# A change to a kernel

A Trainium2 kernel in raw Bass. Each change is traced through the code before it is run; then its result is given, and at the end why.

## The inputs

From the reference program:

~~~python
D_MODEL = 1024
BATCH = 1
SEQ = 256
DEPTH = 1
POOL_WIDTH = D_MODEL // 2
POOL_WINDOWS = (2, 4, 8, 16)
POOL_GROUPS = len(POOL_WINDOWS)
POOL_GROUP_DIM = POOL_WIDTH // POOL_GROUPS
HEAD_DIM = 64
ATTN_WIDTH = D_MODEL - POOL_WIDTH
ATTN_HEADS = ATTN_WIDTH // HEAD_DIM
MIX_WIDTH = POOL_WIDTH + ATTN_WIDTH
MOBA_BLOCK = 256
MOBA_TOPK = 3
Q_CHUNK = 128
ROPE_THETA = 10000.0
MEM_LEN = 256
XATTN_HEADS = 4
XATTN_HEAD_DIM = D_MODEL // XATTN_HEADS
D_FF = 2816
CONV_WIDTH = 3
EPS = 1e-6
GRID_W = 64
CTX_LEN = 256
N_HEADS = 6
QK_NOPE_DIM = 128
QK_ROPE_DIM = 64
V_HEAD_DIM = 128
Q_LORA_RANK = 384
KV_LORA_RANK = 256
MLA_WIDTH = N_HEADS * V_HEAD_DIM
FOURIER_GROUPS = 4
FOURIER_GROUP_DIM = 64
FOURIER_WIDTH = FOURIER_GROUPS * FOURIER_GROUP_DIM
MIX_WIDTH_2 = MLA_WIDTH + FOURIER_WIDTH
IN_PROJ_WIDTH = FOURIER_WIDTH + Q_LORA_RANK + KV_LORA_RANK + QK_ROPE_DIM
ROPE_BASE = 10000.0
Q_BLOCK = 128
N_EXPERTS = 32
TOP_K = 4
D_FF_2 = 1024
SWIGLU_LIMIT = 7.0
RMS_EPS = 1e-6
def setup_inputs(seed=0):
    out = dict(first_inputs(seed))
    for name, value in second_inputs(seed + 1).items():
        if name != "x":
            out[name + "_2"] = value
    return out
def setup_inputs(seed=0):
    import zlib
    import numpy as np
    out = dict(_drawn_inputs(seed))
    spreads = {}
    factors = {'q_norm_g': 2.785,
     'norm_xattn_g': 3.32,
     'xq_norm_g': 3.2,
     'conv_b': 4.195,
     'b_mod_2': 2.775,
     'norm_attn_pre_2': 3.139,
     'norm_attn_post_2': 3.244,
     'norm_ffn_post_2': 5.172,
     'norm_q_lat_2': 7.01,
     'norm_kv_lat_2': 5.187,
     'b_router_2': 3.148,
     'b_gate_2': 8.0,
     'b_up_2': 8.0,
     'b_down_2': 8.0}
    for name, (base, spread) in spreads.items():
        noise = np.random.default_rng([zlib.crc32(name.encode()), seed]).standard_normal(out[name].shape)
        drawn = base * np.exp(spread * noise) if base else spread * noise
        out[name] = __import__('jax').numpy.asarray(drawn.astype(out[name].dtype))
    for name, factor in factors.items():
        out[name] = (out[name] * factor).astype(out[name].dtype)
    return out
~~~

## The kernel

This version passes the check below. Parts that the changes do not touch are left out, as marked.

~~~python
import concourse.bass as bass
import numpy as np
from concourse import mybir
from contextlib import ExitStack
D, T, P = 1024, 256, 128
DC = D // P
RING = 12
TILES = 16
HEADS, HEAD = 8, 64
XHEADS, XHEAD = 4, 256
FF = 2816
FF_CHUNKS = FF // P
LHEADS, NOPE, ROPE, VDIM = 6, 128, 64, 128
QLAT, KVLAT, FOUR = 384, 256, 256
# ... lines 15 to 18 left out
HALF = D // 2
EXTRA_MAX = T * TOPK // (SLOTS + 1)
EPS = 1e-6
LIMIT, ALPHA = 7.0, 1.702
UNPICKED = 16384.0
EXPERT_CHUNKS = ITEM_CHUNKS * EXPERTS
# ... lines 25 to 43 stand in the diff
    + ["a00", "a01"]
    + [n for h in range(LHEADS) for n in
       ([f"a{h + 1}0", f"a{h + 1}1"] if h + 1 < LHEADS else []) + [f"at{h}0", f"at{h}1", f"ao{h}"]]
    + ["w2o0", "w2o1", "w2o2", "w2o3", "m_sum", "y_sum"]
    + ["rt", "ht0", "ht1", "ht2", "ht3", "rk", "gt"]
)
# ... lines 50 to 72 stand in the diff
                  ("before", 128)):
    TABLE[_name] = (sum(n for _, n in TABLE.values()), _n)
TABLE_N = sum(n for _, n in TABLE.values())
PARAM = {}
for _name, _n in (("mem_g", 8), ("mix_g", 8), ("xattn_g", 8), ("ffn_g", 8), ("apre", 8),
                  ("apost", 8), ("fpre", 8), ("fpost", 8), ("pool_scale", 4), ("q_g", 1),
                  ("k_g", 1), ("xq_g", 2), ("xk_g", 2), ("qlat_g", 3), ("kvlat_g", 2),
                  ("b_mod", 48), ("conv_w0", 44), ("conv_w1", 44), ("conv_w2", 44),
# ... lines 81 to 83 left out
def build_program(nc, x_in, mem_in, ctx_in, front_w, gate_w, up_w, down_w, table_in, param_in,
# ... lines 85 to 88 left out
    MUL, ADD, SUB = ALU.mult, ALU.add, ALU.subtract
    stack = ExitStack()
    with stack:
        def sb(name, shape, dtype=F32):
            return stack.enter_context(nc.sbuf_tensor(name, shape, dtype))
        def sem(name):
            return stack.enter_context(nc.semaphore(name))
        ring = sb("ring", [P, RING, TILES * P])
        X = sb("residual", [P, DC, T])
        H = sb("normed", [P, DC, T])
        CT = sb("context_slab", [P, DC, T])
        SQ = sb("squares", [P, DC, T])
        M = sb("memory_slab", [P, DC, T])
        KX = sb("cross_keys_slab", [P, DC, T])
        VX = sb("cross_values_slab", [P, DC, T])
        BIG = sb("big_slab", [P, 3 * DC, T])
        PR = sb("probs_slab", [P, 4, 512])
        PT = sb("probs_turned_slab", [P, DC, T])
        MIX = sb("mixed_slab", [P, DC, T])
# ... lines 108 to 110 left out
        mod = sb("mod", [P, 48, 2])
# ... lines 112 to 120 left out
        def param(name, i=0, n=None):
            at, size = PARAM[name]
            return par[:, at + i:at + i + (n or 1)]
        ident, ones = const("ident"), const("ones")
        QK, TMP, U, V = BIG[:, 0:8, :], BIG[:, 8:16, :], BIG[:, 16:20, :], BIG[:, 20:24, :]
        V1 = V.rearrange("p (t a) n -> p t (a n)", t=2)
# ... lines 127 to 132 stand in the diff
        KR = KX[:, 2:4, :].rearrange("p t n -> p (t n)")
        QR = KX[:, 4:7, :]
        KR_of = [UF.rearrange("p t n -> p (t n)"), KR]
        QN = CT[:, 0:6, :]
        KN = BIG[:, 0:12, :].rearrange("p (h t) n -> p h (t n)", h=LHEADS)
        V2 = BIG[:, 12:24, :].rearrange("p (t a) n -> p t (a n)", t=4)
# ... lines 139 to 146 left out
        XS = M[:, 0:4, :].rearrange("p a (b s) -> p (a b) s", s=2 * SLOTS)
# ... lines 148 to 151 left out
        GT = BIG[:, 8, :]
        PICK = BIG[:, 9, :].rearrange("p (t s) -> p t s", t=2)
        PICKG = BIG[:, 10, :].rearrange("p (t s) -> p t s", t=2)
        b_gate = BIG[:, 11, :].rearrange("p (e c) -> p e c", c=DC)
        b_up = BIG[:, 12, :].rearrange("p (e c) -> p e c", c=DC)
        b_down = BIG[0:EXPERTS, 13:17, :].rearrange("p a n -> p (a n)")
        gates_t = BIG[0:EXPERTS, 17, :]
        router_w = BIG[:, 18, :].rearrange("p (c e) -> p c e", c=DC)
        rb = BIG[:, 19, :]
# ... lines 161 to 165 left out
        rc = BIG[:, 20, :]
# ... lines 167 to 176 left out
        table_e = BIG[:, 21:23, :].rearrange("p a n -> p (a n)").rearrange("p (i e) -> p i e", i=16)
# ... lines 178 to 181 left out
        chunk_here = [sem(f"chunk_here{i}") for i in range(RING)]
        product_done = sem("product_done")
        evacuated = [sem(f"evacuated{i}") for i in range(4)]
        s_in = {n: sem(f"loaded_{n}") for n in
# ... lines 186 to 192 left out
        s_exp = sem("exp_ready")
        s_max = sem("scores_ready")
# ... lines 195 to 200 stand in the diff
        s_ff_silu = sem("ff_silu_done")
        s_ff_tap = sem("ff_tap_done")
# ... lines 203 to 230 left out
        def slot_bank(name):
            return bank[NUMBER[name] % 4]
        def full(eng, name):
            eng.wait_ge(product_done, NUMBER[name] + 1)
        def read(eng, name):
            eng.wait_ge(evacuated[NUMBER[name] % 4], NUMBER[name] // 4 + 1)
# ... lines 237 to 239 left out
        def bcast(ap, n):
            return ap.unsqueeze(2).broadcast_to([ap.shape[0], ap.shape[1], n])
# ... lines 242 to 245 left out
        ff_conv = [[BIG[:, 4 * h + i, :] for i in range(4)] for h in range(2)]
        ff_act = [BIG[:, 8 + i, :] for i in range(4)]
# ... lines 248 to 256 stand in the diff
                if q < 2:
                    sp.wait_ge(s_ff_up, q + 1)
                elif q == FF_STREAM - 1 or (q - 2) % 3 == 2:
                    sp.wait_ge(s_ff_down, (q - 2) // 3 + 1)
                else:
                    sp.wait_ge(s_ff_up, 2 + 2 * ((q - 2) // 3) + (q - 2) % 3 + 1)
            for n in range(FRONT):
                if n >= RING:
                    before = n - RING
                    if STREAM[before] is None:
                        ff_released(before - FF_FIRST)
                    else:
                        full(sp, STREAM[before])
                load(n)
            def load_part(w, e, c, at):
                sp.dma_start(ring[:, (FRONT + at) % RING, :], w[e, c])\
                    .then_inc(chunk_here[(FRONT + at) % RING], 16)
            for part, w in enumerate((gate_w, up_w)):
                for c in range(PART):
                    full(sp, STREAM[FRONT + PART * part + c - RING])
                    load_part(w, 0, c, PART * part + c)
            for part, (w, e) in enumerate(((gate_w, 1), (up_w, 1), (down_w, 0))):
                for c in range(PART):
                    at = PART * part + c
                    if at < RING - 2 * PART:
                        full(sp, STREAM[FRONT + 2 * PART + at - RING])
                    else:
                        sp.wait_ge(s_chunk, 2 * PART + at - RING + 1)
                    load_part(w, e, c, 2 * PART + at)
            with sp.Fori(2, EXPERTS) as e:
                for part, w in enumerate((gate_w, up_w, down_w)):
                    for c in range(PART):
                        sp.wait_ge(s_chunk, (e - 1) * ITEM_CHUNKS + (part * PART + c + 2 * PART + 1 - RING))
                        load_part(w, e - 1 if part == 2 else e, c, 2 * PART + PART * part + c)
            for c in range(PART):
                sp.wait_ge(s_chunk, EXPERT_CHUNKS - PART + c - RING + 1)
                load_part(down_w, EXPERTS - 1, c, 2 * PART + c)
            sp.wait_ge(s_router, 3)
            n = sp.value_load(n_extra[0:1, 0:1], min_val=0, max_val=EXTRA_MAX)
            with sp.If(n > 0):
                with sp.Fori(0, n) as i:
                    e = sp.value_load(extra_e[0:1, bass.ds(i, 1)], min_val=0, max_val=EXPERTS - 1)
                    for part, w in enumerate((gate_w, up_w, down_w)):
                        for c in range(PART):
                            at = PART * part + c
                            sp.wait_ge(s_chunk, i * ITEM_CHUNKS + (EXPERT_CHUNKS + at - RING + 1))
                            load_part(w, e, c, at)
            sp.wait_ge(s_final, 1)
            sp.dma_start(out, H[:, :, :]).then_inc(s_out, 16)
            sp.wait_ge(s_out, 16)
        @block.gpsimd
        def _(pool):
            pool.dma_start(tab[:, :], table_in).then_inc(s_in["tab"], 16)
            pool.dma_start(CT[:, :, :], ctx_in).then_inc(s_in["ctx"], 16)
            pool.dma_start(pool_w, pool_w_in).then_inc(s_in["pool"], 16)
            full(pool, "co3")
            pool.dma_start(DFT[:, 0:5, :], dft_in[:, 0:5, :]).then_inc(s_in["dft"], 16)
            pool.dma_start(DFT[:, 6:8, :], dft_in[:, 5:7, :]).then_inc(s_in["dft"], 16)
            pool.dma_start(DFT[:, 5, :], fourier_w_in).then_inc(s_in["dft"], 16)
            full(pool, f"ao{LHEADS - 1}")
            pool.dma_start(b_gate, b_gate_in).then_inc(s_in["moe_tables"], 16)
            pool.dma_start(b_up, b_up_in).then_inc(s_in["moe_tables"], 16)
            pool.dma_start(b_down, b_down_in).then_inc(s_in["moe_tables"], 16)
            pool.dma_start(router_w, router_w_in).then_inc(s_in["wr"], 16)
            pool.dma_start(router_b, router_b_in.partition_broadcast(P)).then_inc(s_in["wr"], 16)
            pool.wait_ge(s_in["wr"], 32)
            pool.wait_ge(s_in["moe_tables"], 48)
        @block.tensor
        def _(pe):
            turn = [0]
            def begin(name):
                assert PRODUCTS[turn[0]] == name, (PRODUCTS[turn[0]], name)
                if turn[0] >= 4:
                    read(pe, PRODUCTS[turn[0] - 4])
                turn[0] += 1
                return slot_bank(name)
            def end(mm):
                mm.then_inc(product_done, 1)
            opened = set()
            def tile(n, width=1):
                c, t = divmod(n, TILES)
                if c not in opened:
                    pe.wait_ge(chunk_here[c % RING], 16 * (c // RING + 1))
                    opened.add(c)
                return ring[:, c % RING, t * P:(t + width) * P]
            def project(name, first, k_chunks, moving, m_chunks=2, width=T):
                o = begin(name)
                for m in range(m_chunks):
                    for k in range(k_chunks):
                        mm = pe.matmul(o[:, m * width:(m + 1) * width], tile(first + m * k_chunks + k),
                                       moving(k), start=(k == 0), stop=(k == k_chunks - 1))
                end(mm)
            def sum_squares(name, chunks, ready, of=SQ):
                pe.wait_ge(s_sq, ready)
                o = begin(name)
# ... lines 352 to 371 stand in the diff
                for j in range(2):
                    project(f"{w}{j}", (FIRST_CHUNK[w] + j) * TILES, DC, h_of)
            for t in range(2):
                o = begin(f"v{t}")
                for k in range(DC):
                    mm = pe.matmul(o[:, :], H[:, k, t * P:(t + 1) * P],
                                   tile(FIRST_CHUNK["v"] * TILES + 4 * k, 4),
                                   start=(k == 0), stop=(k == DC - 1))
                end(mm)
            for i, name in enumerate(("qs0", "qs1", "ks0", "ks1")):
                pe.wait_ge(s_sq, 4 + i)
                o = begin(name)
                end(pe.matmul(o[:, :], const("blocks"), SQ[:, 2 * i:2 * i + 2, :], start=True, stop=True))
            pe.wait_ge(s_pooled, 1)
            pe.wait_ge(s_in["pool"], 16)
            for j in range(2):
                o = begin(f"pm{j}")
                for g in range(2):
                    mm = pe.matmul(o[:, g * T:(g + 1) * T], pool_w[:, 2 * j + g, :],
                                   MIX[:, 4 + 2 * j + g, :], start=True, stop=True)
                end(mm)
            pe.wait_ge(s_h, 2)
            for j in range(4):
                project(f"kx{j}", (FIRST_CHUNK["kx"] + j) * TILES, DC, lambda k: M[:, k, :])
            def head_sums(name, j, ready):
                pe.wait_ge(s_sq, ready)
                o = begin(name)
# ... lines 399 to 402 left out
                end(mm)
            head_sums("kxs0", 0, 9)
            head_sums("kxs1", 1, 11)
            for i, name in enumerate(("qr0", "qr1", "kr0", "kr1")):
# ... lines 407 to 418 stand in the diff
                if h == 0:
                    pe.wait_ge(s_rot, 4)
                o = begin(f"s{h}")
# ... lines 422 to 424 left out
                end(pe.matmul(o[:, P:P + T], q[:, P:T], k, start=True, stop=True))
            def turn_probs(h):
                pe.wait_ge(s_soft, h + 1)
                o = begin(f"t{h}")
                p = PR[:, h % 4, :]
                pe.transpose(o[:, 0:P], p[:, 0:P], ident)
                pe.transpose(o[:, P:2 * P], p[:, P:2 * P], ident)
                end(pe.transpose(o[:, 2 * P:3 * P], p[:, 2 * P:3 * P], ident))
            def attend(j):
                o = begin(f"o{j}")
# ... lines 435 to 443 left out
                    mm = pe.matmul(to[:, P:T], V1[:, 1, h * HEAD:(h + 1) * HEAD],
                                   PTu[:, h % 4, T:T + P], start=False, stop=True)
# ... lines 446 to 475 stand in the diff
                for t in range(2):
                    for c in range(2):
# ... lines 478 to 484 stand in the diff
                for m in range(2):
                    for t in range(2):
# ... lines 487 to 492 stand in the diff
                for d in range(2):
                    for m in range(2):
# ... lines 495 to 497 left out
                end(mm)
            for h in range(XHEADS):
                read(pe, f"co{h}")
            for j in range(4):
                project(f"xo{j}", (FIRST_CHUNK["xo"] + j) * TILES, DC, lambda k: MIX[:, k, :])
            sum_squares("f_sum", DC, 17)
            def ff_chunk(q):
                c = FF_FIRST + q
                return c % RING, 16 * (c // RING + 1)
            def ff_up(f, slot, here, first):
                pe.wait_ge(chunk_here[slot], here)
                if not first:
                    pe.wait_ge(s_ff_conv, f - 3)
                return ring[:, slot, :]
            def ff_up_matmuls(bank_at, w, ):
                for half in range(2):
                    for k in range(DC):
                        mm = pe.matmul(bank[bank_at][:, half * T:(half + 1) * T],
                                       w[:, (half * DC + k) * P:(half * DC + k + 1) * P],
                                       H[:, k, :], start=(k == 0), stop=(k == DC - 1))
                mm.then_inc(s_ff_up, 1)
            def ff_down_matmuls(s_parity, w, first):
                for i in range(2):
                    for m in range(DC):
                        mm = pe.matmul(ff_total[m // 2][:, (m % 2) * T:(m % 2 + 1) * T],
                                       w[:, (i * DC + m) * P:(i * DC + m + 1) * P],
                                       ff_act[2 * s_parity + i],
                                       start=(first and i == 0 and m % 2 == 0), stop=True,
# ... lines 526 to 533 left out
            def ff_pair(s, k, turns, first=False, early=False):
# ... lines 535 to 541 left out
                ff_down_matmuls((k - 1) % 2, ring[:, slot, :], first)
            ff_pair(1, 1, 0, first=True, early=True)
            with pe.Fori(0, 2) as r:
                for k in range(2, 6):
                    ff_pair(r * 4 + k, k, r)
            ff_pair(10, 10, 0)
            slot, here = ff_chunk(FF_STREAM - 1)
# ... lines 549 to 555 stand in the diff
            project("cro", in2 + 16, DC, lambda k: CT[:, k, :], m_chunks=1)
            sum_squares("n_sum", DC, 18)
            pe.wait_ge(s_h, 15)
            project("xkv", in2, DC, h_of)
            project("xrq", in2 + 16, DC, h_of)
            project("xql", in2 + 32, DC, h_of)
            project("xfo", in2 + 48, DC, h_of)
            pe.wait_ge(s_sq, 19)
            o = begin("kvs")
# ... lines 565 to 567 left out
            end(mm)
            o = begin("qls")
            for c in range(3):
                mm = pe.matmul(o[:, 0:T], ones, SQ[:, 4 + c, :], start=(c == 0), stop=(c == 2))
            end(mm)
            o = begin("kro")
            read(pe, "xrq")
            end(pe.matmul(o[:, 0:T], const("turn2"), KR[:, 0:T], start=True, stop=True))
            pe.wait_ge(s_in["dft"], 48)
            read(pe, "xfo")
            for t in range(2):
                o = begin(f"fa{t}")
# ... lines 580 to 582 left out
                end(mm)
            o = begin("fb")
# ... lines 585 to 594 left out
            end(mm)
            o = begin("fw")
# ... lines 597 to 601 left out
            up2 = FIRST_CHUNK["up2"] * TILES
# ... lines 603 to 659 left out
            pe.wait_ge(s_in["wr"], 32)
# ... lines 661 to 688 left out
            pe.wait_ge(s_in["moe_tables"], 48)
# ... lines 690 to 705 left out
            def expert_product(to, tokens, chunks, first, turns):
                for c in chunks:
                    n = FRONT + first + c
                    pe.wait_ge(chunk_here[n % RING], turns * 16 + 16 * (n // RING + 1))
# ... lines 710 to 814 left out
        def _(act):
            n_act, n_sq, n_exp, n_root = [0], [0], [0], [0]
            def step(ins):
                ins.then_inc(s_act, 1)
                n_act[0] += 1
                act.wait_ge(s_act, n_act[0])
            def squares(out_, in_):
                act.activation(out_, in_, ACT.Square).then_inc(s_sq, 1)
                n_sq[0] += 1
                act.wait_ge(s_sq, n_sq[0])
            def root(name, out_, in_, scale):
                full(act, name)
                evac(act, act.activation(out_, in_, ACT.Sqrt, bias=eps[:, 0:1], scale=scale), name)
            def square_and_copy(name, sq, to, in_):
                full(act, name)
                squares(sq, in_)
                evac(act, act.activation(to, in_, ACT.Copy), name)
# ... lines 832 to 844 stand in the diff
            squares(SQ[:, :, :], CT[:, :, :])
            root("ctx_sum", ctx_rstd[:, :], slot_bank("ctx_sum")[:, 0:T], 1.0 / D)
            act.activation(param("c", 0, 16), param("c", 0, 16), ACT.Silu).then_inc(s_silu_c, 1)
# ... lines 848 to 850 left out
            for name in ("u0", "u1"):
                j = int(name[1])
                copy_out(name, U[:, 2 * j:2 * j + 2, :], pair(slot_bank(name)))
            for t in range(2):
                copy_out(f"v{t}", V1[:, t, :], slot_bank(f"v{t}")[:, :])
            for i, name in enumerate(("qs0", "qs1", "ks0", "ks1")):
                root(name, SQ[:, 2 * i:2 * i + 2, :], pair(slot_bank(name)), 1.0 / HEAD)
            for j in range(4):
                if j == 0:
                    act.wait_ge(s_h, 6)
                square_and_copy(f"kx{j}", SQ[:, 2 * j:2 * j + 2, :], KX[:, 2 * j:2 * j + 2, :],
# ... lines 862 to 868 stand in the diff
            def exps(ranges, unit, at, in_, scale, done=None):
                act.wait_ge(s_max, unit + 1)
# ... lines 871 to 880 left out
                else:
                    ins.then_inc(s_exp, 1)
# ... lines 883 to 892 stand in the diff
                copy_out(f"t{h}", PTu[:, h % 4, 0:3 * P], slot_bank(f"t{h}")[:, 0:3 * P])
            for j in (2, 3):
# ... lines 895 to 900 stand in the diff
                    act.wait_ge(s_h, 10)
                square_and_copy(f"xq{j}", SQ[:, 2 * j:2 * j + 2, :], QK[:, 2 * j:2 * j + 2, :],
                                pair(slot_bank(f"xq{j}")))
            for j in range(2):
                root(f"xqs{j}", SQ[:, 4 * j:4 * j + 2, :], pair(slot_bank(f"xqs{j}")), 1.0 / XHEAD)
# ... lines 906 to 911 stand in the diff
                copy_out(f"co{h}", MIX[:, 2 * h:2 * h + 2, :], pair(slot_bank(f"co{h}")))
            read(act, "xo3")
            squares(SQ[:, :, :], X[:, :, :])
            root("f_sum", SQ[:, 0, :], slot_bank("f_sum")[:, 0:T], 1.0 / D)
            def ff_base(f, b, at, first):
                act.wait_ge(s_ff_up, f + 1)
                if not first:
                    act.wait_ge(s_ff_act, f - 3)
                for half in range(2):
                    c0 = half * FF_CHUNKS
                    ins = act.activation(ff_conv[half][b], bank[b][:, half * T:(half + 1) * T],
                                         ACT.Identity, bias=par[:, bass.ds(PARAM["conv_b"][0] + c0 + f, 1)],
                                         scale=par[:, bass.ds(PARAM["conv_w2"][0] + c0 + f, 1)])
# ... lines 925 to 940 left out
            copy_out("ckv", KVL[:, :, T:2 * T], pair(slot_bank("ckv")))
            copy_out("cro", KR[:, T:2 * T], slot_bank("cro")[:, 0:T])
            act.wait_ge(s_h, 14)
            squares(SQ[:, :, :], X[:, :, :])
            root("n_sum", SQ[:, 0, :], slot_bank("n_sum")[:, 0:T], 1.0 / D)
            copy_out("xkv", KVL[:, :, 0:T], pair(slot_bank("xkv")))
            full(act, "xrq")
            step(act.activation(KR[:, 0:T], slot_bank("xrq")[:, 0:T], ACT.Copy))
            evac(act, act.activation(QL[:, 0, :], slot_bank("xrq")[:, T:2 * T], ACT.Copy), "xrq")
            copy_out("xql", QL[:, 1:3, :], pair(slot_bank("xql")))
            copy_out("xfo", UF[:, :, :], pair(slot_bank("xfo")))
            act.wait_ge(s_h, 15)
            step(act.activation(SQ[:, 4:7, :], QL, ACT.Square))
            squares(SQ[:, 0:4, :].rearrange("p (c t) n -> p c (t n)", c=2), KVL)
            root("kvs", SQ[:, 0:2, :], pair(slot_bank("kvs")), 1.0 / KVLAT)
            root("qls", SQ[:, 4, :], slot_bank("qls")[:, 0:T], 1.0 / QLAT)
# ... lines 957 to 1043 left out
            squares(SQ[:, :, :], MIX2)
            act.wait_ge(s_base, 2)
            act.activation(SQ[:, 0, :], bank_gate[:, 0:T], ACT.Sqrt, bias=eps[:, 0:1],
                           scale=1.0 / D).then_inc(s_root, 1)
        @block.vector
        def _(dve):
            n_dve, n_h, n_soft, n_rot = [0], [0], [0], [0]
            def step(ins, to=s_dve, n=n_dve):
                ins.then_inc(to, 1)
                n[0] += 1
                dve.wait_ge(to, n[0])
# ... lines 1055 to 1064 left out
            def add_products(names, stage=True):
                for j, name in enumerate(names):
# ... lines 1067 to 1079 stand in the diff
                    step(dve.scalar_tensor_tensor(out=gains[:, gain_at, :], in0=m, scalar=1.0,
                                                  in1=param(gain, 0, DC), op0=ADD, op1=MUL))
                else:
                    step(dve.tensor_tensor(gains[:, gain_at, :], m, param(gain, 0, DC), MUL))
            step(dve.memset(eps[:, :], EPS))
            dve.wait_ge(s_in["par"], 16)
            dve.wait_ge(s_in["tab"], 16)
            read(dve, "x_sum")
            step(dve.reciprocal(MIX[:, 0, :], MIX[:, 0, :]))
            dve.wait_ge(s_in["x"], 16)
            scale_all(H, X, lambda c: param("mix_g", c), MIX[:, 0, :], DC)
            read(dve, "mem_sum")
            step(dve.reciprocal(SQ[:, 0, :], SQ[:, 0, :]))
            dve.wait_ge(s_in["mem"], 16)
            scale_all(M, M, lambda c: param("mem_g", c), SQ[:, 0, :], DC)
            read(dve, "ctx_sum")
# ... lines 1096 to 1099 left out
            for src, dst, g, w in ((U, A, 0, 1), (A, B, 1, 2), (B, A, 2, 4), (A, B, 3, 8)):
                step(dve.tensor_copy(dst[:, g:4, 0:w], src[:, g:4, 0:w]))
                step(dve.tensor_tensor(dst[:, g:4, w:T], src[:, g:4, w:T], src[:, g:4, 0:T - w], ADD))
            for g in range(4):
                s = (A, B)[g % 2]
                inv = const("inverse")[:, 16 * g:16 * g + 16]
                pooled = MIX[:, 4 + g, :]
# ... lines 1107 to 1115 left out
            for i, name in enumerate(("qs0", "qs1", "ks0", "ks1")):
# ... lines 1117 to 1120 left out
                normed(dve.scalar_tensor_tensor(out=qk, in0=qk, scalar=param("q_g" if i < 2 else "k_g"),
                                                in1=rs, op0=MUL, op1=MUL))
            for j in range(2):
                full(dve, f"pm{j}")
                for g in range(2):
                    ins = dve.tensor_scalar(MIX[:, 2 * j + g, :],
                                            slot_bank(f"pm{j}")[:, g * T:(g + 1) * T],
                                            param("pool_scale", 2 * j + g), None, MUL)
# ... lines 1129 to 1131 left out
            def turn(name, to, tmp, cos, sin, chunks):
# ... lines 1133 to 1136 left out
                step(dve.tensor_tensor(to, to, tmp, ADD), s_rot, n_rot)
            def cross_norm(names, of, gain):
                for j, name in enumerate(names):
# ... lines 1140 to 1142 left out
                    for c in range(4):
                        a = of[:, 4 * j + c, :]
                        ins = dve.scalar_tensor_tensor(out=a, in0=a, scalar=param(gain, c % 2),
                                                       in1=SQ[:, 4 * j + c // 2, :], op0=MUL, op1=MUL)
                        if c < 3:
                            step(ins)
# ... lines 1149 to 1154 stand in the diff
                s = s[:, 0:len(ranges)]
                step(dve.reciprocal(s, s))
                for i, (a, b) in enumerate(ranges):
# ... lines 1158 to 1163 left out
            def causal_max(h):
                full(dve, f"s{h}")
                p = PR[:, h % 4, :]
                evac(dve, dve.scalar_tensor_tensor(out=p[:, 0:3 * P], in0=slot_bank(f"s{h}")[:, 0:3 * P],
                                                   scalar=HEAD ** -0.5, in1=const("causal"),
                                                   op0=MUL, op1=ADD), f"s{h}")
                step(dve.tensor_reduce(stats[:, 2 * h:2 * h + 1], p[:, 0:P], AX.X, ALU.max, negate=True))
                step(dve.tensor_reduce(stats[:, 2 * h + 1:2 * h + 2], p[:, P:3 * P], AX.X, ALU.max,
                                       negate=True), s_max, n_max)
            for h in range(4):
                causal_max(h)
# ... lines 1175 to 1187 stand in the diff
                step(dve.scalar_tensor_tensor(out=CT[:, c, :], in0=CT[:, c, :], scalar=gains[:, 1, c:c + 1],
                                              in1=ctx_rstd[:, :], op0=MUL, op1=MUL))
            for c in range(DC):
# ... lines 1191 to 1203 stand in the diff
                    step(dve.tensor_reduce(stats[:, 2 * (unit % 8) + i:2 * (unit % 8) + i + 1],
                                           slot_bank(name)[:, a:b], AX.X, ALU.max, negate=True))
                s = stats[:, 2 * (unit % 8):2 * (unit % 8) + len(ranges)]
                step(dve.tensor_scalar(s, s, scale, None, MUL), s_max, n_max)
            for h in range(XHEADS):
                raw_max(((0, T), (T, 2 * T)), HEADS + h, f"c{h}", XHEAD ** -0.5)
# ... lines 1210 to 1217 stand in the diff
            scale_all(H, X, lambda c: param("ffn_g", c), SQ[:, 0, :], DC)
            def ff_taps(f, b):
                dve.wait_ge(s_ff_base, f + 1)
                for half in range(2):
                    ps, to = bank[b][:, half * T:(half + 1) * T], ff_conv[half][b]
                    for back, taps in ((1, "conv_w1"), (2, "conv_w0")):
                        w = par[:, bass.ds(PARAM[taps][0] + half * FF_CHUNKS + f, 1)]
                        ins = dve.scalar_tensor_tensor(out=to[:, back:T], in0=ps[:, 0:T - back],
                                                       scalar=w, in1=to[:, back:T], op0=MUL, op1=ADD)
# ... lines 1227 to 1252 left out
            for j in range(4):
                ins = dve.tensor_tensor(X[:, 2 * j:2 * j + 2, :], pair(ff_total[j]),
                                        X[:, 2 * j:2 * j + 2, :], ADD)
# ... lines 1256 to 1263 stand in the diff
                scale_all(H, X, lambda c: gains[:, gain_at, c:c + 1], rs, DC, last=False)
                for c in range(DC):
                    ins = dve.tensor_scalar(H[:, c, :], H[:, c, :], mod[:, shift * DC + c, 0:1],
                                            None, ADD)
# ... lines 1268 to 1270 left out
            modulated("n_sum", SQ[:, 0, :], 0, 0)
# ... lines 1272 to 1274 left out
            for c in range(2):
                for t in range(2):
                    kv = KVL[:, c, t * T:(t + 1) * T]
                    ins = dve.scalar_tensor_tensor(out=kv, in0=kv, scalar=param("kvlat_g", c),
# ... lines 1279 to 1284 left out
            scale_all(QL, QL, lambda c: param("qlat_g", c), SQ[:, 4, :], 3)
            dve.wait_ge(s_in["dft"], 48)
# ... lines 1287 to 1316 left out
            dve.wait_ge(s_in["wr"], 32)
# ... lines 1318 to 1456 left out
            dve.tensor_tensor(H[:, :, :], X[:, :, :], MIX2, ADD).then_inc(s_final, 1)
# ... lines 1458 to 1470 left out
    half = HEAD // 2
# ... lines 1472 to 1508 left out
def stationary(w):
    k, m = w.shape
    return w.reshape(k // P, P, m // P, P).transpose(2, 0, 1, 3).reshape(-1, P, P)
def moving(w):
    k, m = w.shape
    return w.reshape(k // P, P, m // P, P).transpose(0, 2, 1, 3).reshape(-1, P, P)
def lay_out(i):
# ... lines 1516 to 1518 left out
    w_xkv, w_in2 = a["w_xkv"][0], a["w_in_2"][0]
    q_up = a["w_q_up_2"][0].reshape(QLAT, LHEADS, NOPE + ROPE)
# ... lines 1521 to 1530 stand in the diff
    for s in range(FF_CHUNKS // 2):
        tiles += [both(2 * s), both(2 * s + 1)]
        if s:
            tiles += [down[2 * s - 2], down[2 * s - 1]]
    tiles += [down[FF_CHUNKS - 2], down[FF_CHUNKS - 1]]
# ... lines 1536 to 1542 stand in the diff
              stationary(kv_up[:, :, :NOPE].reshape(KVLAT, -1)),
              stationary(q_up[:, :, :NOPE].reshape(QLAT, -1)),
              stationary(q_up[:, :, NOPE:].reshape(QLAT, -1)),
              np.zeros((13, P, P), f), stationary(a["w_out_2"][0])]
    front = np.concatenate(tiles).reshape(FRONT, TILES, P, P).transpose(0, 2, 1, 3)
    def experts(w):
        return w[0].reshape(EXPERTS, PART, 2, P, D).transpose(0, 1, 3, 2, 4)\
            .reshape(EXPERTS, PART, P, 2 * D)
    feature_major = lambda v: v.reshape(T, DC, P).transpose(2, 1, 0)
    columns = lambda v: v.reshape(-1, P).T
# ... lines 1553 to 1556 left out
    for name, source in (("mem_g", "norm_mem_g"), ("mix_g", "norm_mix_g"),
                         ("xattn_g", "norm_xattn_g"), ("ffn_g", "norm_ffn_g"),
                         ("apre", "norm_attn_pre_2"), ("apost", "norm_attn_post_2"),
                         ("fpre", "norm_ffn_pre_2"), ("fpost", "norm_ffn_post_2"),
                         ("pool_scale", "pool_scale"), ("xq_g", "xq_norm_g"),
                         ("xk_g", "xk_norm_g"), ("qlat_g", "norm_q_lat_2"),
                         ("kvlat_g", "norm_kv_lat_2"), ("b_mod", "b_mod_2"), ("conv_b", "conv_b")):
# ... lines 1564 to 1568 left out
    put("c", np.stack([columns(a["c_2"][0]), columns(a["c_ctx_2"])], 2).reshape(P, 16))
# ... lines 1570 to 1575 left out
    per_expert = lambda b: b[0].reshape(EXPERTS, 2, 4, P).transpose(3, 0, 2, 1).reshape(P, EXPERTS, DC)
    return {
        "x": feature_major(a["x"][0]), "mem": feature_major(a["mem"][0]),
        "ctx": feature_major(a["ctx_2"][0]), "front_w": front.reshape(FRONT, P, TILES * P),
        "gate_w": experts(a["w_gate_2"]), "up_w": experts(a["w_up_2"]),
        "down_w": experts(a["w_down_2"]), "table": table, "param": par,
        "pool_w": a["pool_w"][0].transpose(1, 0, 2), "dft": dft,
        "fourier_w": four.reshape(P, T),
        "router_w": a["w_router_2"][0].reshape(DC, P, EXPERTS).transpose(1, 0, 2),
# ... lines 1585 to 1602 left out
~~~

## The check

Each version is built for the chip and then run in the instruction-level simulator with its race detector on. The run must end, and the outputs must be finite and agree with the reference within bounds. A version can fail by a data race, a semaphore race, a deadlock, NaN or inf, wrong values, a read of memory that it has not written, or a refusal by the build. The simulator fills memory that was never written with NaN and refuses most reads of bytes that still belong to an earlier tile.

## Change 1, to the kernel above

~~~diff
--- before.py
+++ after.py
@@ -25,19 +25,20 @@
 assert RING == ITEM_CHUNKS
 NEG = -1.0e30
 PRODUCTS = (
-    ["mem_sum", "x_sum", "ctx_sum"]
+    ["x_sum", "mem_sum", "ctx_sum"]
     + ["q0", "q1", "k0", "k1", "u0", "u1", "v0", "v1"]
     + ["qs0", "qs1", "ks0", "ks1", "pm0", "pm1"]
     + ["kx0", "kx1", "kx2", "kx3", "kxs0", "kxs1"]
     + ["qr0", "qr1", "kr0", "kr1"]
-    + ["vx00", "vx01", "vx10", "vx11"]
-    + ["s0", "s1", "s2", "s3", "mod0", "t0", "t1", "t2", "t3", "s4", "s5", "s6", "s7", "mod1"]
-    + ["o0", "o1", "t4", "t5", "t6", "t7", "o2", "o3"]
-    + ["wo0", "wo1", "wo2", "wo3", "mod2", "xn_sum"]
-    + ["xq0", "xq1", "xq2", "xq3", "xqs0", "xqs1", "mod3"]
-    + ["c0", "c1", "c2", "c3", "mod4", "ct0", "ct1", "ct2", "ct3", "co0", "co1", "co2", "co3"]
+    + ["s0", "s1", "s2", "s3", "vx00", "vx01", "t0", "t1", "t2", "t3", "s4", "s5", "s6", "s7"]
+    + ["mod0", "vx10", "vx11"]
+    + ["o0", "o1", "t4", "t5", "t6", "t7", "modt0", "o2", "o3"]
+    + ["wo0", "wo1", "wo2", "wo3", "mod1", "xn_sum", "modt1"]
+    + ["xq0", "xq1", "xq2", "xq3", "xqs0", "xqs1"]
+    + ["c0", "c1", "c2", "c3", "mod2", "ct0", "ct1", "ct2", "ct3", "modt2"]
+    + ["co0", "co1", "co2", "co3"]
     + ["xo0", "xo1", "xo2", "xo3", "f_sum"]
-    + ["mod5", "ckv", "cro", "n_sum", "xkv", "xrq", "xql", "xfo"]
+    + ["ckv", "cro", "n_sum", "xkv", "xrq", "xql", "xfo"]
     + ["kvs", "qls", "kro", "fa0", "fa1", "fb", "fw"]
     + ["va00", "va01", "va10", "va11", "va20", "va21", "va30", "va31"]
     + ["kn0", "kn1", "kn2", "kn3", "kn4", "kn5", "qn0", "qn1", "qn2", "qp0", "qp1", "qt0", "qt1"]
@@ -50,23 +51,24 @@
 NUMBER = {name: n for n, name in enumerate(PRODUCTS)}
 STREAM = (
     ["q0", "q1", "k0", "k1", "u0", "u1", "v1", "v1"]
-    + ["kx0", "kx1", "kx2", "kx3", "vx01", "vx01", "vx11", "vx11"]
-    + ["mod0"] * 4 + ["mod1"] * 4 + ["wo0", "wo1", "wo2", "wo3"] + ["mod2"] * 4
-    + ["xq0", "xq1", "xq2", "xq3"] + ["mod3"] * 4 + ["mod4"] * 4 + ["xo0", "xo1", "xo2", "xo3"]
+    + ["kx0", "kx1", "kx2", "kx3", "vx01", "vx01"] + ["mod0"] * 8 + ["vx11", "vx11"]
+    + ["wo0", "wo1", "wo2", "wo3"] + ["mod1"] * 8
+    + ["xq0", "xq1", "xq2", "xq3"] + ["mod2"] * 8 + ["xo0", "xo1", "xo2", "xo3"]
 )
 FF_FIRST = len(STREAM)
 FF_STREAM = 3 * (FF_CHUNKS // 2)
 STREAM += [None] * FF_STREAM
 FF_AFTER = len(STREAM)
 STREAM += (
-    ["mod5"] * 4 + ["xkv", "xrq", "xql", "xfo"]
+    ["xkv", "xrq", "xql", "xfo"]
     + ["kn1", "qn1", "qp0", "qp1"] + ["w2o0", "w2o1", "w2o2", "w2o3"]
 )
 FRONT = len(STREAM)
-FIRST_CHUNK = {"q": 0, "k": 2, "u": 4, "v": 6, "kx": 8, "vx": 12, "mod0": 16, "mod1": 20, "wo": 24,
-               "mod2": 28, "xq": 32, "mod3": 36, "mod4": 40, "xo": 44, "ff": FF_FIRST,
-               "mod5": FF_AFTER, "in2": FF_AFTER + 4, "up2": FF_AFTER + 8, "w2o": FF_AFTER + 12}
-assert FF_FIRST % RING == 0 and FF_FIRST == 48
+FIRST_CHUNK = {"q": 0, "k": 2, "u": 4, "v": 6, "kx": 8, "vx": 12, "mod0": 14, "vx1": 22, "wo": 24,
+               "mod1": 28, "xq": 36, "mod2": 40, "xo": 48, "ff": FF_FIRST,
+               "in2": FF_AFTER, "up2": FF_AFTER + 4, "w2o": FF_AFTER + 8}
+assert FF_FIRST == FIRST_CHUNK["xo"] + 4
+MOD_ROUNDS, MOD_N = 3, 2 * D
 TABLE = {}
 for _name, _n in (("causal", 384), ("ident", 128), ("ones", 128), ("blocks", 128), ("turn1", 128),
                   ("turn2", 128), ("cos1", 256), ("sin1", 256), ("inverse", 64), ("iota", 128),
@@ -127,6 +129,8 @@
         VXt = VX[:, :, :].rearrange("p (t a) n -> p t (a n)", t=2)
         PTu = PT[:, :, :].rearrange("p (h a) n -> p h (a n)", h=4)
         pool_w = PR[:, 0, :].rearrange("p (g d) -> p g d", g=4)
+        c_pad = BIG[:, 8, :].rearrange("p (c v) -> p c v", c=DC)
+        mod_n = BIG[:, 9:11, :].rearrange("p a n -> p (a n)")
         QL = M[:, 0:3, :]
         KVL = M[:, 3:7, :].rearrange("p (c t) n -> p c (t n)", c=2)
         UF = KX[:, 0:2, :]
@@ -195,6 +199,7 @@
         s_rot = sem("rotated_ready")
         s_pooled = sem("pooled_ready")
         s_silu_c = sem("silu_c_ready")
+        s_c_pad = sem("conditions_ready")
         s_ff_up = sem("ff_up_done")
         s_ff_base = sem("ff_conv_base")
         s_ff_conv = sem("ff_conv_done")
@@ -248,9 +253,9 @@
         block = stack.enter_context(nc.Block())
         @block.sync
         def _(sp):
+            sp.dma_start(X[:, :, :], x_in).then_inc(s_in["x"], 16)
             sp.dma_start(par[:, :], param_in).then_inc(s_in["par"], 16)
             sp.dma_start(M[:, :, :], mem_in).then_inc(s_in["mem"], 16)
-            sp.dma_start(X[:, :, :], x_in).then_inc(s_in["x"], 16)
             def load(n):
                 sp.dma_start(ring[:, n % RING, :], front_w[n]).then_inc(chunk_here[n % RING], 16)
             def ff_released(q):
@@ -352,20 +357,26 @@
                 for k in range(chunks):
                     mm = pe.matmul(o[:, 0:T], ones, of[:, k, :], start=(k == 0), stop=(k == chunks - 1))
                 end(mm)
-            def modulation(i):
-                o = begin(f"mod{i}")
-                if i == 0:
-                    pe.wait_ge(s_silu_c, 1)
-                for m in range(DC):
-                    for k in range(DC):
-                        mm = pe.matmul(o[:, 2 * m:2 * m + 2],
-                                       tile(FIRST_CHUNK[f"mod{i}"] * TILES + m * DC + k),
-                                       param("c", 2 * k, 2), start=(k == 0), stop=(k == DC - 1))
+            def modulation(r):
+                o = begin(f"mod{r}")
+                if r == 0:
+                    pe.wait_ge(s_c_pad, 1)
+                for k in range(DC):
+                    w = tile((FIRST_CHUNK[f"mod{r}"] + k) * TILES, TILES)
+                    for q in range(4):
+                        mm = pe.matmul(o[32 * q:32 * (q + 1), :], c_pad[:, k, :],
+                                       w[:, 512 * q:512 * (q + 1)], start=(k == 0), stop=(k == DC - 1))
+                end(mm)
+            def turn_modulation(r):
+                o = begin(f"modt{r}")
+                read(pe, f"mod{r}")
+                for j in range(4):
+                    mm = pe.transpose(o[:, j * P:(j + 1) * P], mod_n[:, j * P:(j + 1) * P], ident)
                 end(mm)
             h_of = lambda k: H[:, k, :]
             pe.wait_ge(s_in["tab"], 16)
-            sum_squares("mem_sum", DC, 1)
-            sum_squares("x_sum", DC, 2, H)
+            sum_squares("x_sum", DC, 1, H)
+            sum_squares("mem_sum", DC, 2)
             sum_squares("ctx_sum", DC, 3)
             pe.wait_ge(s_h, 1)
             for w in "qku":
@@ -407,12 +418,12 @@
                 pe.wait_ge(s_h, 3 + i)
                 o = begin(name)
                 end(pe.matmul(o[:, :], const("turn1"), QK[:, 2 * i:2 * i + 2, :], start=True, stop=True))
-            for half in range(2):
+            def cross_values(half):
+                first = FIRST_CHUNK["vx1" if half else "vx"] * TILES
                 for t in range(2):
                     o = begin(f"vx{half}{t}")
                     for k in range(DC):
-                        mm = pe.matmul(o[:, :], M[:, k, t * P:(t + 1) * P],
-                                       tile((FIRST_CHUNK["vx"] + 2 * half) * TILES + 4 * k, 4),
+                        mm = pe.matmul(o[:, :], M[:, k, t * P:(t + 1) * P], tile(first + 4 * k, 4),
                                        start=(k == 0), stop=(k == DC - 1))
                     end(mm)
             def scores(h):
@@ -446,30 +457,32 @@
                 end(mm)
             for h in range(4):
                 scores(h)
-            modulation(0)
+            cross_values(0)
             for h in range(4):
                 turn_probs(h)
             for h in range(4, 8):
                 scores(h)
-            modulation(1)
+            modulation(0)
+            cross_values(1)
             attend(0)
             attend(1)
             for h in range(4, 8):
                 turn_probs(h)
+            turn_modulation(0)
             attend(2)
             attend(3)
             read(pe, "o3")
             read(pe, "o2")
             for j in range(4):
                 project(f"wo{j}", (FIRST_CHUNK["wo"] + j) * TILES, DC, lambda k: MIX[:, k, :])
-            modulation(2)
+            modulation(1)
             sum_squares("xn_sum", DC, 12)
+            turn_modulation(1)
             pe.wait_ge(s_h, 10)
             for j in range(4):
                 project(f"xq{j}", (FIRST_CHUNK["xq"] + j) * TILES, DC, h_of)
             head_sums("xqs0", 0, 14)
             head_sums("xqs1", 1, 16)
-            modulation(3)
             for h in range(XHEADS):
                 pe.wait_ge(s_h, 11 + h // 2)
                 o = begin(f"c{h}")
@@ -478,7 +491,7 @@
                         mm = pe.matmul(o[:, t * T:(t + 1) * T], QK[:, 2 * h + c, t * P:(t + 1) * P],
                                        KX[:, 2 * h + c, :], start=(c == 0), stop=(c == 1))
                 end(mm)
-            modulation(4)
+            modulation(2)
             for h in range(XHEADS):
                 pe.wait_ge(s_soft, HEADS + h + 1)
                 o = begin(f"ct{h}")
@@ -487,6 +500,7 @@
                         mm = pe.transpose(o[:, m * T + t * P:m * T + (t + 1) * P],
                                           PR[:, h, t * T + m * P:t * T + (m + 1) * P], ident)
                 end(mm)
+            turn_modulation(2)
             for h in range(XHEADS):
                 o = begin(f"co{h}")
                 read(pe, f"ct{h}")
@@ -549,7 +563,6 @@
             pe.wait_ge(chunk_here[slot], here)
             pe.wait_ge(s_ff_act, FF_CHUNKS)
             ff_down_matmuls(0, ring[:, slot, :], False)
-            modulation(5)
             in2 = FIRST_CHUNK["in2"] * TILES
             pe.wait_ge(s_h, 9)
             project("ckv", in2, DC, lambda k: CT[:, k, :])
@@ -832,13 +845,13 @@
             def copy_out(name, to, in_):
                 full(act, name)
                 evac(act, act.activation(to, in_, ACT.Copy), name)
+            act.wait_ge(s_in["x"], 16)
+            squares(H[:, :, :], X[:, :, :])
             act.wait_ge(s_in["mem"], 16)
             squares(SQ[:, :, :], M[:, :, :])
-            act.wait_ge(s_in["x"], 16)
-            squares(H[:, :, :], X[:, :, :])
             act.wait_ge(s_dve, 1)
+            root("x_sum", MIX[:, 0, :], slot_bank("x_sum")[:, 0:T], 1.0 / D)
             root("mem_sum", SQ[:, 0, :], slot_bank("mem_sum")[:, 0:T], 1.0 / D)
-            root("x_sum", MIX[:, 0, :], slot_bank("x_sum")[:, 0:T], 1.0 / D)
             act.wait_ge(s_in["par"], 16)
             act.wait_ge(s_h, 2)
             act.wait_ge(s_in["ctx"], 16)
@@ -862,7 +875,7 @@
                                 pair(slot_bank(f"kx{j}")))
             for j in range(2):
                 root(f"kxs{j}", SQ[:, 4 * j:4 * j + 2, :], pair(slot_bank(f"kxs{j}")), 1.0 / XHEAD)
-            for half in range(2):
+            def cross_values(half):
                 for t in range(2):
                     copy_out(f"vx{half}{t}", VXt[:, t, half * 512:(half + 1) * 512],
                              slot_bank(f"vx{half}{t}")[:, :])
@@ -883,10 +896,13 @@
             halves = ((0, P), (P, P + T))
             for h in range(4):
                 exps(halves, h, h % 4, PR[:, h % 4, :], 1.0)
+            cross_values(0)
             for h in range(4):
                 copy_out(f"t{h}", PTu[:, h % 4, 0:3 * P], slot_bank(f"t{h}")[:, 0:3 * P])
             for h in range(4, 8):
                 exps(halves, h, h % 4, PR[:, h % 4, :], 1.0)
+            copy_out("mod0", mod_n, slot_bank("mod0")[:, :])
+            cross_values(1)
             for j in (0, 1):
                 copy_out(f"o{j}", MIX[:, 4 + j, :], slot_bank(f"o{j}")[:, 0:T])
             for h in range(4, 8):
@@ -895,6 +911,7 @@
                 copy_out(f"o{j}", MIX[:, 4 + j, :], slot_bank(f"o{j}")[:, 0:T])
             read(act, "wo3")
             squares(SQ[:, :, :], X[:, :, :])
+            copy_out("mod1", mod_n, slot_bank("mod1")[:, :])
             root("xn_sum", SQ[:, 0, :], slot_bank("xn_sum")[:, 0:T], 1.0 / D)
             for j in range(4):
                 if j == 0:
@@ -906,6 +923,7 @@
             for h in range(XHEADS):
                 exps(((0, T), (T, 2 * T)), HEADS + h, h, slot_bank(f"c{h}"), XHEAD ** -0.5,
                      done=f"c{h}")
+            copy_out("mod2", mod_n, slot_bank("mod2")[:, :])
             for h in range(XHEADS):
                 copy_out(f"ct{h}", PTu[:, h, :], slot_bank(f"ct{h}")[:, :])
             for h in range(XHEADS):
@@ -1067,13 +1085,13 @@
                     full(dve, name)
                     evac(dve, dve.tensor_tensor(X[:, 2 * j:2 * j + 2, :], pair(slot_bank(name)),
                                                 X[:, 2 * j:2 * j + 2, :], ADD), name)
-            def take_mod(i):
-                name = f"mod{i}"
+            def take_mod(r):
+                name, n = f"modt{r}", MOD_N // P
                 full(dve, name)
                 evac(dve, dve.tensor_tensor(
-                    mod[:, i * DC:(i + 1) * DC, :],
-                    slot_bank(name)[:, 0:2 * DC].rearrange("p (m v) -> p m v", v=2),
-                    bcast(param("b_mod", i * DC, DC), 2), ADD), name)
+                    mod[:, r * n:(r + 1) * n, :],
+                    slot_bank(name)[:, :].rearrange("p (m v) -> p m v", v=32)[:, :, 0:2],
+                    bcast(param("b_mod", r * n, n), 2), ADD), name)
             def fold(gain_at, gain, i, v, plus_one):
                 m = mod[:, i * DC:(i + 1) * DC, v]
                 if plus_one:
@@ -1149,6 +1167,10 @@
                     normed(ins)
             for i, name in enumerate(("qr0", "qr1", "kr0", "kr1")):
                 turn(name, QK[:, 2 * i:2 * i + 2, :], TMP[:, 0:2, :], const("cos1"), const("sin1"), 2)
+            step(dve.memset(c_pad, 0.0))
+            dve.wait_ge(s_silu_c, 1)
+            dve.tensor_copy(c_pad[:, :, 0:2], param("c", 0, 16).rearrange("p (c v) -> p c v", v=2))\
+                .then_inc(s_c_pad, 1)
             cross_norm(("kxs0", "kxs1"), KX, "xk_g")
             def normalise(ranges, unit, at):
                 s = stats[:, 32 + 2 * (unit % 8):34 + 2 * (unit % 8)]
@@ -1175,13 +1197,12 @@
             for h in range(4):
                 dve.wait_ge(s_exp, h + 1)
                 normalise(halves, h, h % 4)
-            take_mod(0)
             for h in range(4, 8):
                 causal_max(h)
             for h in range(4, 8):
                 dve.wait_ge(s_exp, h + 1)
                 normalise(halves, h, h % 4)
-            take_mod(1)
+            take_mod(0)
             fold(0, "apre", 1, 0, True)
             fold(1, "apre", 1, 1, True)
             for c in range(DC):
@@ -1191,13 +1212,12 @@
                 step(dve.tensor_scalar(CT[:, c, :], CT[:, c, :], mod[:, c, 1:2], None, ADD),
                      *((s_dve, n_dve) if c + 1 < DC else (s_h, n_h)))
             add_products(["wo0", "wo1", "wo2", "wo3"])
-            take_mod(2)
-            fold(2, "apost", 2, 0, False)
             read(dve, "xn_sum")
             step(dve.reciprocal(SQ[:, 0, :], SQ[:, 0, :]))
             scale_all(H, X, lambda c: param("xattn_g", c), SQ[:, 0, :], DC)
+            take_mod(1)
+            fold(2, "apost", 2, 0, False)
             cross_norm(("xqs0", "xqs1"), QK, "xq_g")
-            take_mod(3)
             def raw_max(ranges, unit, name, scale):
                 full(dve, name)
                 for i, (a, b) in enumerate(ranges):
@@ -1210,8 +1230,9 @@
             for h in range(XHEADS):
                 read(dve, f"c{h}")
                 normalise(((0, T), (T, 2 * T)), HEADS + h, h)
-            take_mod(4)
+            take_mod(2)
             fold(3, "fpre", 4, 0, True)
+            fold(4, "fpost", 5, 0, False)
             add_products(["xo0", "xo1", "xo2", "xo3"])
             read(dve, "f_sum")
             step(dve.reciprocal(SQ[:, 0, :], SQ[:, 0, :]))
@@ -1256,8 +1277,6 @@
                 if j < 3:
                     step(ins)
             normed(ins)
-            take_mod(5)
-            fold(4, "fpost", 5, 0, False)
             def modulated(name, rs, gain_at, shift):
                 read(dve, name)
                 step(dve.reciprocal(rs, rs))
@@ -1521,10 +1540,12 @@
     kv_up = a["w_kv_up_2"][0].reshape(KVLAT, LHEADS, NOPE + VDIM)
     tiles = [stationary(w_in[:, 512:1024]), stationary(w_in[:, 1024:1536]),
              stationary(w_in[:, 0:512]), moving(w_in[:, 1536:2048]),
-             stationary(w_xkv[:, 0:D]), moving(w_xkv[:, D:D + 512]), moving(w_xkv[:, D + 512:])]
-    mod = lambda n: stationary(a["w_mod_2"][0][:, n * D:(n + 1) * D])
-    tiles += [mod(0), mod(1), stationary(a["w_out"][0]), mod(2), stationary(a["w_xq"][0]), mod(3),
-              mod(4), stationary(a["w_xo"][0])]
+             stationary(w_xkv[:, 0:D]), moving(w_xkv[:, D:D + 512])]
+    def mod(r):
+        w = a["w_mod_2"][0][:, r * MOD_N:(r + 1) * MOD_N].reshape(DC, P, 4, 4, P)
+        return w.transpose(0, 3, 2, 1, 4).reshape(-1, P, P)
+    tiles += [mod(0), moving(w_xkv[:, D + 512:]), stationary(a["w_out"][0]), mod(1),
+              stationary(a["w_xq"][0]), mod(2), stationary(a["w_xo"][0])]
     up = stationary(w_up).reshape(2, FF_CHUNKS, DC, P, P)
     down = moving(w_down).reshape(FF_CHUNKS, DC, P, P)
     both = lambda n: up[:, n].reshape(-1, P, P)
@@ -1536,7 +1557,7 @@
     f0 = FOUR
     q0, kv0, r0 = f0, f0 + QLAT, f0 + QLAT + KVLAT
     rope = w_in2[:, r0:r0 + ROPE]
-    tiles += [mod(5), stationary(w_in2[:, kv0:kv0 + KVLAT]),
+    tiles += [stationary(w_in2[:, kv0:kv0 + KVLAT]),
               stationary(np.concatenate([rope, rope], 1)), stationary(w_in2[:, q0:q0 + QLAT]),
               stationary(w_in2[:, 0:FOUR]),
               moving(kv_up[:, :, NOPE:].reshape(KVLAT, -1)),
~~~

### Trace

1. Hunks in order, facts only.
 - `PRODUCTS`: x_sum/mem_sum swapped; six `mod` products become `mod0..2` plus `modt0..2`; `vx` moves among the scores.
 - `STREAM`, `FIRST_CHUNK`: mod groups of 8 chunks, vx split, `FF_FIRST` assert changed; `MOD_N = 2048`.
 - Views `c_pad` = BIG[8] as [P,8,32] and `mod_n` = BIG[9:11] as [P,512]; semaphore `s_c_pad`.
 - SP: x loaded first.
 - PE: new `modulation`, `turn_modulation`, `cross_values`; calls moved.
 - ACT: square/root order, `cross_values`, three `mod_n` copies.
 - DVE: `take_mod`, c_pad fill, moved folds.
 - Host: tile order and the mod layout.

2. Product numbers. x_sum 0, mem_sum 1, ctx_sum 2, q0..v1 3-10, qs0..pm1 11-16, kx0..kxs1 17-22, qr0..kr1 23-26, s0..s3 27-30, vx00/01 31-32, t0..t3 33-36, s4..s7 37-40, mod0 41, vx10/11 42-43, o0/o1 44-45, t4..t7 46-49, modt0 50, o2/o3 51-52, wo 53-56, mod1 57, xn_sum 58, modt1 59, xq 60-63, xqs 64-65, c 66-69, mod2 70, ct 71-74, modt2 75, co 76-79, xo 80-83, f_sum 84, ckv 85. The old list also put ckv at 85 (mod5 was 84), so later banks and counts are unshifted. PE calls follow this list, so `assert PRODUCTS[turn[0]] == name` holds.

3. Opening order. ACT squares H first (s_sq 1), then SQ (s_sq 2). PE uses `sum_squares("x_sum", DC, 1, H)` then `("mem_sum", DC, 2)`. Roots follow in that order, each behind `full`. DVE overwrites H only after `read(dve, "x_sum")` and M after `read(dve, "mem_sum")`. X is guarded on both engines by `s_in["x"]`. Consistent.

4. Does the ring still line up? Chunks: q,k,u,v 0-7; kx 8-11; vx0 12-13; mod0 14-21; vx1 22-23; wo 24-27; mod1 28-35; xq 36-39; mod2 40-47; xo 48-51; FF 52-84; tail 85-96; FRONT 97, as before. Host tiles: 32 per 512-column block, 64 for w_xkv's first half, 128 per mod: 8+4+2+8+2+4+8+4+8+4 = 52 chunks. The tail at 85 is in2, also 85 before, so `STREAM[FRONT + ... - RING]` starts at xkv.
 - Load 14 waits for chunk 2's user `k0`; 24 waits vx01; 28 waits mod0; 40 waits mod1; 52 waits mod2; 64 waits FF q=0. Each releasing product precedes on PE any use of the chunk it admits.

5. The dropped `FF_FIRST % RING == 0`: 52 % 12 = 4. `ff_chunk` computes `c % RING, 16 * (c // RING + 1)` with FF_FIRST included, and a loop turn of four pairs moves 12 chunks, hence the same slot and +16 on the count. SP's FF loads are unrolled, and `ff_released(before - FF_FIRST)` is relative. The body of `ff_pair` is left out; nothing printed needs the multiple of 12.

6. Modulation matmul shapes. Stationary `c_pad[:, k, :]` is [128,32], moving is [128,512] fp32, output `o[32q:32q+32, :]` is one bank. Four groups are open together in one bank, each with `start=(k == 0)`. Would one clear another? The Trainium skill's PSUM page says the zero region is bank times written quadrants and that groups in different quadrants are independent; q = 0..3 take quadrants 0..3 exactly. The TensorE page permits output start partitions 0/32/64/96. All 128 partitions get written, so the transpose input contains no NaN.

7. Layout. Host reshape (k, p, a, b, n), transposed (k, b, a, p, n): chunk k, tile 4b+a. Slice q holds b=q, a=0..3. Thus row 32q+v, column 128j+n is output channel 512j+128q+n, chunk m=4j+q. The transpose of block j puts it at partition n, column 128j+32q+v = 32(4j+q)+v. `take_mod` splits v=32 and takes 0:2, so index m=4j+q agrees. Last trip r=2: mod[32:48] with b_mod 32:48. Condition columns (c v) match `np.stack(..., 2)`.

8. Who fills c_pad? `step(dve.memset(c_pad, 0.0))` completes, then `wait_ge(s_silu_c, 1)`, copy, `then_inc(s_c_pad, 1)`; PE waits for it at r=0. TMP[0:2] overlaps BIG[8:10], but turn's last write is a waited `step` before the memset. Apart from `c_pad` itself and `mod_n`, printed uses of BIG[8:12] next occur in `ff_act`, after `FF` products that PE issues behind modt2. The silu precedes any ACT wait on these DVE results, so no cycle.

9. mod_n reuse. ACT writes it after `full` of mod0 (PE is past s_c_pad, so DVE's TMP work is over), PE reads after `read(pe, "mod0")`. ACT's second write waits for product 57, beyond modt0 at 50; the third for 70, beyond modt1 at 59. In-order matmul completion closes this write-after-read.

10. Deadlock walk over begin's four-back wait.
 - vx00 (31) needs s0, evacuated by `causal_max`; t2 (35) needs vx00, and ACT reaches cross_values(0) after exps 0-3, fed by DVE alone. s4 (37) needs t0; ACT copies it before exps 4.
 - mod0 (41) needs s4 by DVE; o1 (45) needs mod0, copied after exps 4-7, fed by s7 (40). t4 needs vx10 and t5 needs vx11, both before o0 on ACT. t7 needs o1. modt0 (50) needs t4, copied by ACT.
 - wo1 (54) needs modt0, taken by DVE before `add_products`. mod1 (57) needs wo0. ACT waits at mod1 before root xn_sum while PE's xn_sum needs only s_sq 12, given before: no cycle. xq3 (63) needs modt1; DVE takes it after scale_all, which needs only xn_sum's root. xq1 needs mod1, already copied.
 - mod2 (70) needs c0 by exps; ct3 (74) needs mod2, copied before ct0 on ACT; co3 (79) needs modt2, taken by DVE after the normalises, which need no later PE product.
 Every wait has an earlier supplier.

11. s_sq and s_h counts: no squares or normed calls are added, so 12, 14, 16, 17 stand. One s_dve step is added; the only printed outside wait is `s_dve, 1`, still the eps memset.

12. f_sum now sits in bank 0, where FF f=0 writes. FF reads H, scaled after `read(dve, "f_sum")`. The PE wait for H lies in left-out lines, but those matmuls need it for H anyway; xo banks were drained before f_sum's squares through `read(act, "xo3")`.

13. Moved consumers: fold apre uses 8:16 and CT shift 0:8, covered by r=0; apost 16:24 by r=1; modulated shifts below 32 by r=1; fpre 32:40 and fpost 40:48 by r=2. VX is complete (43) before co0; M is rewritten only by ckv's copies, well after vx11.

14. Weighing: no fault follows from the printed lines. The riskiest new access is the four interleaved quadrant groups in one bank, closed by `o[32 * q:32 * (q + 1), :]` landing on quadrant boundaries; next is c_pad over TMP, closed by turn's stepped last add. Residual doubt lies in unseen FF lines. The forecast is a pass.

Verdict before the run: it passes the check (chance of passing: 88 in 100).

### Result

The version passed the check.

## Why change 1 passed

A near version deadlocked:

~~~text
DeadlockException: Deadlock detected!
simulate(): machine quiescent with 12 timeline(s) still parked — deadlock:
  Core 0: PE waits for DVE, DVE waits for ACT, ACT waits for PE.
  The program has branches, so an instruction said to be still to come may never run.
  Core 0: PE is stuck at I-1145 (EventSemaphore, just before kernel.py:351): evacuated3 (Sem116) is 14 and must be >= 15. DVE I-4133 (TensorTensor, kernel.py:1091) would add 1, but comes 12 instructions after I-4111, where DVE is stuck; 25 more instructions would add to it.
[cut]
~~~

From that version to this one:

~~~diff
--- before.py
+++ after.py
@@ -1216,7 +1216,7 @@
             step(dve.reciprocal(SQ[:, 0, :], SQ[:, 0, :]))
             scale_all(H, X, lambda c: param("xattn_g", c), SQ[:, 0, :], DC)
-            cross_norm(("xqs0", "xqs1"), QK, "xq_g")
             take_mod(1)
             fold(2, "apost", 2, 0, False)
+            cross_norm(("xqs0", "xqs1"), QK, "xq_g")
             def raw_max(ranges, unit, name, scale):
                 full(dve, name)
~~~

The tightest place is bank 3. `modt1` is product 59 and `xq3` is 63, so `begin("xq3")` waits until `modt1` is evacuated: `evacuated[3]` at 59 // 4 + 1 = 15. `take_mod(1)` alone supplies that increment, and it stands before `cross_norm(("xqs0", "xqs1"), QK, "xq_g")`. All DVE needs ahead of it is `read(dve, "xn_sum")`, whose product and root precede every `xq` product, and `modt1` itself.

The near version has the two in the opposite order. Its message shows PE at `evacuated3` 14 of 15, and a DVE TensorTensor that would add 1 but comes 12 instructions after the place where DVE is stuck. That is `take_mod(1)` behind `cross_norm`. The names of the other two waits are not in the message. Likely DVE waits for the root of `xqs0`, and ACT, which must do `square_and_copy` for all four `xq` products first, waits for `xq3`. PE cannot begin `xq3`, so the ring closes.

The deciding rule comes from the code: a product reuses the bank of the product four earlier, so the evacuation of `modt1` may not stand behind a DVE wait that needs `xq3`.

The trace in hindsight. The forecast was right. Step 10 decided it: "xq3 (63) needs modt1; DVE takes it after scale_all, which needs only xn_sum's root" is the edge that the near version breaks, and its product numbers recount correctly.

Step 13 is false in "M is rewritten only by ckv's copies": `xkv` is also copied into `KVL`, and `xrq` and `xql` into `QL`, both views of `M`. All of these come after `vx11`, so the conclusion holds.

Step 12's "bank 0, where FF f=0 writes" rests on left-out lines before `ff_pair`. Step 5 also left the body of `ff_pair` open; the pass settles in the simulator that starting FF at chunk 52 works. The quadrant groups of step 6 passed there as well; a chip run is not run.

To carry over. When products are added to a list whose banks rotate by four, check for each that its evacuation precedes, on the evacuating engine, every wait that depends on the product four places later.
